# A change to a kernel

A Trainium2 kernel in raw Bass. Each change is traced through the code before it is run; then its result is given, and at the end why.

## The inputs

From the reference program:

~~~python
D_MODEL = 1024
BATCH = 1
SEQ = 256
DEPTH = 1
PLE_DIM = 256
CONV_WIDTH = D_MODEL // 2
CONV_HEADS = 8
CONV_K = 3
SGU_WIDTH = D_MODEL // 2
SGU_HEADS = 8
SGU_HEAD_DIM = SGU_WIDTH // SGU_HEADS
CHUNK = 128
MIX_WIDTH = CONV_WIDTH + SGU_WIDTH
IN_PROJ_WIDTH = 3 * CONV_WIDTH + 2 * SGU_WIDTH
N_GROUPS = 4
EXPERTS_PER_GROUP = 8
TOP_K_INNER = 2
D_EXPERT = D_MODEL // 2
EPS = 1e-6
CHUNK_2 = 64
CONV_DIM = D_MODEL // 2
CONV_WIDTH_2 = 31
N_HEADS = 8
HEAD_DIM = 64
ATT_DIM = N_HEADS * HEAD_DIM
QBLOCK = 128
D_FF = ((8 * D_MODEL + 3 * 256 - 1) // (3 * 256)) * 256
IN_COLS = 2 * CONV_DIM + 3 * ATT_DIM + 2 * D_MODEL
_drawn_inputs = setup_inputs
def setup_inputs(seed=0):
    out = dict(first_inputs(seed))
    for name, value in second_inputs(seed + 1).items():
        if name != "x":
            out[name + "_2"] = value
    return out
def setup_inputs(seed=0):
    import zlib
    import numpy as np
    out = dict(_drawn_inputs(seed))
    spreads = {}
    factors = {'b_group': 2.791,
     'b_router': 3.754,
     'g_ple': 6.17,
     'conv_ln_b_2': 5.093,
     'b_conv_branch_2': 2.992}
    for name, (base, spread) in spreads.items():
        noise = np.random.default_rng([zlib.crc32(name.encode()), seed]).standard_normal(out[name].shape)
        drawn = base * np.exp(spread * noise) if base else spread * noise
        out[name] = __import__('jax').numpy.asarray(drawn.astype(out[name].dtype))
    for name, factor in factors.items():
        out[name] = (out[name] * factor).astype(out[name].dtype)
    return out
~~~

## The kernel

This version passes the check below. Parts that the changes do not touch are left out, as marked.

~~~python
from contextlib import ExitStack
import numpy as np
import concourse.bass as bass
from concourse import mybir
F32 = mybir.dt.float32
R32 = mybir.dt.float32r
I32 = mybir.dt.int32
ALU = mybir.AluOpType
ACT = mybir.ActivationFunctionType
AX = mybir.AxisListType.X
M, ADD, SUB, MAX = ALU.mult, ALU.add, ALU.subtract, ALU.max
T = 256
# ... lines 13 to 36 left out
def stream():
# ... lines 38 to 40 left out
    out += [("ab", 0), ("cb", 0)] + [("out2", i) for i in range(2)]
    out += [("fup", i) for i in range(11)] + [("fdn", i) for i in range(6)]
    return out
class Sig:
# ... lines 45 to 53 left out
    def at(self, *key):
        return self.sem, self.n[key if len(key) != 1 else key[0]]
    def up(self, *key):
        key = key if len(key) != 1 else key[0]
        assert self.earlier is None or self.earlier.done == len(self.earlier.keys), (key, self.earlier.keys)
        assert self.done < len(self.keys) and self.keys[self.done] == key, (key, self.keys[self.done:self.done + 1])
        self.done += 1
        return self.sem, 1
# ... lines 62 to 64 left out
    def up(self):
        self.n += 1
        return self.sem, 1
    def at(self):
        return self.sem, self.n
def build(nc, dr, out_ap):
    ctx = ExitStack()
    with ctx:
# ... lines 73 to 90 left out
        ps = [ctx.enter_context(nc.psum_tensor(f"ps{i}", [128, 512], F32)) for i in range(8)]
# ... lines 92 to 118 left out
        s_half, l_second, l_xT2 = sem("half"), sem("l_second"), sem("l_xT2")
# ... lines 120 to 131 left out
        WH = nc.alloc_sbuf_tensor_at("wh", [128, 8, 1024], R32, offset=ring_at + 16 * SLOT)
        WL = nc.alloc_sbuf_tensor_at("wl", [128, 8, 1024], R32, offset=ring_at + 24 * SLOT)
# ... lines 134 to 136 left out
        P = ([("in1", 0, j) for j in range(4)] + [("in1", 1, i) for i in range(2)]
# ... lines 138 to 142 left out
             + [("ab", 0, j) for j in range(8)] + [("cb", 0, j) for j in range(8)]
# ... lines 144 to 146 left out
             + [("fdn", k, 0) for k in range(16, 22)] + [("fdn", "half")] + [("fdn", k, 1) for k in range(16, 22)])
        proj = sig("proj", P)
        def freed_by(i):
            (name, n), j = pieces[i]
            if name in ("ab", "cb"):
                return proj.at(name, 0, 2 * j + 1)
            if name == "fdn":
                return proj.at(name, 4 * n + j, 1)
            if name == "out1" or (name, n) in (("in1", 1), ("in2", 4)):
                return proj.at(name, n, 1)
            return proj.at(name, n, j)
        hi = sig("hi", range(len(pieces)))
        lo = sig("lo", range(len(pieces)))
        def piece_view(v, name):
            if name == "fdn":
                return v
            return v.rearrange("p (c n) -> p c n", c=4 if name in ("cb", "ab") else 8)
        def raw_piece(i):
            (name, n), j = pieces[i]
            w = slot(name, n)
            if name == "fdn":
                return w[:, j * 1024:j * 1024 + 1024]
            if name == "pgate":
                return piece_view(w[:, j * 1024:j * 1024 + 1024], name)
            w = 256 * j if name in ("cb", "ab") else 128 * j, w
            return piece_view(w[1], name)[:, :, w[0]:w[0] + (256 if name in ("cb", "ab") else 128)]
        def wh(i):
            return piece_view(WH[:, i % 8, :], pieces[i][0][0])
        def wl(i):
            return piece_view(WL[:, i % 8, :], pieces[i][0][0])
        def quarter(name, x):
            if x == 3:
                return loaded("pgate", 0)
            return l_quarter[name][x]
        def last_in(k):
            return order[max(x for x in range(N1) if place[x][0] == k)]
        gu = sig("gu", [(q, k) for q in range(NP) for k in "gu"])
        dn = sig("dn", [(q, n) for q in range(NP) for n in range(2)])
        ppm = sig("ppm", range(4))
        def emptied(name, n):
            if name in ("g", "u"):
                return [gu.at(n // 2, name)]
            if name == "d":
                return [dn.at(n // 2, 1)]
            return [lo.at(max(i for i, (key, _) in enumerate(pieces) if key == (name, n)))]
        split_to = {"act": 0, "dve": 0}
        def split_hi(e, n):
            for i in range(split_to["act"], min(n, len(pieces))):
                (name, m), j = pieces[i]
                if i == 1:
                    e.wait_ge(l_second, 16)
                elif i == 2:
                    e.wait_ge(s_half, 16)
                elif (name, m) == ("pgate", 0):
                    e.wait_ge(*quarter("pgate", j))
                elif j == 0:
                    e.wait_ge(*loaded(name, m))
                if FIRST <= i < FIRST + 8 and i % 4 == 0:
                    for k in ((4, 6) if i % 8 < 4 else (5, 7)):
                        e.wait_ge(*emptied(*last_in(k))[0])
                elif i >= 8:
                    e.wait_ge(*freed_by(i - 8))
                e.activation(wh(i), raw_piece(i), ACT.Copy).then_inc(*hi.up(i))
            split_to["act"] = max(split_to["act"], min(n, len(pieces)))
        def split_lo(e, n):
            for i in range(split_to["dve"], min(n, len(pieces))):
                e.wait_ge(*hi.at(i))
                e.tensor_tensor(wl(i), raw_piece(i), wh(i), SUB).then_inc(*lo.up(i))
# ... lines 215 to 227 stand in the diff
                between()
            e.wait_ge(*lo.at(i))
            for c in range(cn):
                k = mm(e, out, wl(i)[:, c, s], xh[:, c, :], False, c == cn - 1)
            k.then_inc(*proj.up(name, n, j if sub is None else 2 * j + sub))
        def four(e, outs, name, n, xh, xl, ready, first=None, at=None, rounded_rows=None):
            i0 = n_piece[(name, n), 0]
            for j in range(4):
                e.wait_ge(*hi.at(i0 + j))
                if first is None:
                    e.wait_ge(*lo.at(i0 + j))
            if first is not None:
                for c in range(8):
                    e.wait_ge(*first.at(c))
                    for j in range(4):
                        mm(e, outs[j], wh(i0 + j)[:, c, :], xh[:, c, :], c == 0, False)
                for j in range(4):
                    e.wait_ge(*lo.at(i0 + j))
                    for c in range(8):
                        mm(e, outs[j], wl(i0 + j)[:, c, :], xh[:, c, :], False, False)
                if at is not None:
                    at(e, 8)
            for c in range(8):
                if rounded_rows is not None:
                    for d in ([0, 1] if c == 0 else [c + 1] if c < 7 else []):
                        e.wait_ge(*rounded_rows.at(d))
                        for j in range(4):
                            mm(e, outs[j], wh(i0 + j)[:, d, :], xh[:, d, :], d == 0, False)
                            mm(e, outs[j], wl(i0 + j)[:, d, :], xh[:, d, :], False, False)
                e.wait_ge(*ready.at(c))
                for j in range(4):
                    if first is None and rounded_rows is None:
                        mm(e, outs[j], wh(i0 + j)[:, c, :], xh[:, c, :], c == 0, False)
                        mm(e, outs[j], wl(i0 + j)[:, c, :], xh[:, c, :], False, False)
                    k = mm(e, outs[j], wh(i0 + j)[:, c, :], xl[:, c, :], False, c == 7)
                    if c == 7:
                        k.then_inc(*proj.up(name, n, j))
                if first is None and at is not None:
                    at(e, c)
        def four_late(e, outs, name, n, xh, xl, ready, at):
            i0 = n_piece[(name, n), 0]
            for j in range(4):
                e.wait_ge(*hi.at(i0 + j))
            for c in range(8):
                e.wait_ge(*ready.at(c))
                for j in range(4):
                    mm(e, outs[j], wh(i0 + j)[:, c, :], xh[:, c, :], c == 0, False)
                    mm(e, outs[j], wh(i0 + j)[:, c, :], xl[:, c, :], False, False)
                at(e, c)
            for j in range(4):
                e.wait_ge(*lo.at(i0 + j))
                for c in range(8):
                    k = mm(e, outs[j], wl(i0 + j)[:, c, :], xh[:, c, :], False, c == 7)
                k.then_inc(*proj.up(name, n, j))
        def wide(e, out, name, n, i, xh, xl, ready=None, halves=(range(8),)):
            i0 = n_piece[(name, n), 0]
            sl = slice(i * 128, i * 128 + 128)
# ... lines 285 to 291 stand in the diff
                    mm(e, out, xl[:, c, sl], vh[:, :, c, :], False, False)
# ... lines 293 to 299 stand in the diff
            n = len(ready)
            for c in range(n):
                e.wait_ge(*ready[c])
                k = mm(e, out, w, src[:, c, :], c == 0, c == n - 1)
            k.then_inc(*means.up(key))
        means = sig("means", ["r1", "r3", "r5", "r4", "mu", "var", "r6", "r7"])
        roots = sig("roots", ["r1", "rt", "vv", "r2", "r3", "r45", "r4", "rs", "r6", "r7", "o0", "o1"])
        recips = sig("recips", ["r1", "rt", "vv", "r2", "r3", "r45", "rs", "r4", "r7", "r6", "o0", "o1"])
        def root(e, key, dst, src, squared=0):
            e.activation(dst, src, ACT.Sqrt, bias=eps[:, squared:squared + 1]).then_inc(*roots.up(key))
        def recip(e, key, dst):
            e.wait_ge(*roots.at(key))
            e.reciprocal(dst, dst).then_inc(*recips.up(key))
        vc, ac = Chain(sem("dve_steps")), Chain(sem("act_steps"))
        l_xT, l_vec, l_xk, l_bb, l_ws, l_cst, l_wr, l_pT, l_lb, l_gb = (
            sem("l_" + n) for n in ("xT", "vec", "xk", "bb", "ws", "cst", "wr", "pT", "lb", "gb"))
        s_out = sem("s_out")
        l_quarter = {"g": ((l_xT, 48), (l_vec, 48), (l_xk, 64)), "u": ((l_cst, 48), (l_wr, 48), (l_pT, 48)),
                     "d": ((l_lb, 48), (l_bb, 160), (l_ws, 80)), "pgate": ((s_half, 32), (l_second, 32), (l_xT2, 32))}
        XT = A(0, 8, 256)
        XK = A(2048, 2, 1024)
        SQ0 = A(6144, 8, 256)
        WS = A(8192, 8, 256)
        PP = A(4096, 8, 256)
        o = 12288
        VG = A(o, 2, 512)
        UG = A(o + 1024, 4, 256)
        Z = A(o + 2048, 4, 258)
        CR = A(o + 3080, 4, 256)
        BB = A(o + 4104, 4, 128)
        PT = A(o + 4864, 2, 256)
        PPW = A(o + 2560, 2, 1024)
        SM = A(o + 5384, 720)
        R2B = A(9216, 256)
        R1B = A(9472, 256)
        XGH, XGL = rounded("in_h", 10240, 8, 256), rounded("in_l", 0, 8, 256)
        MIXH, MIXL = rounded("mix_h", 6144, 8, 256), rounded("mix_l", 4096, 8, 256)
        LB = SM[:, 0:36]
        RT, VS, VM, VV, R2 = (SM[:, x:x + 2] for x in (40, 42, 44, 46, 48))
        R2P = SM[:, 704:708].rearrange("p (n i) -> p n i", n=2)
        wsv = WS[:, 0:4, :].rearrange("p a (h t) -> p (a h) t", h=2)
        made = sig("made", ["eps", "ones", "zpad", "gsq", "gpre"])
        xg_h = sig("x_hi", range(8))
        sq0_v, sq0_a, sq0_p = sig("sq0_v", [0, 2]), sig("squares", [4, 6]), sig("sq0_p", range(1, 8, 2))
        xg = sig("x_lo", range(8))
        u_ = sig("u", range(4))
        gelu_u = sig("gelu_u", range(4))
        gelu_v = sig("gelu_v", range(2))
        vn = sig("vn", range(2))
        msk = sig("msk", [0])
        cgate = sig("cgate", range(4))
        zx = sig("zx", range(4))
        conv = sig("conv", range(4))
        sgu = sig("sgu", range(4))
        mixed = sig("mixed", range(4))
        mix_h = xg_h.then([0, 1, 4, 5, 6, 7, 2, 3])
        bgate = sig("bgate", range(4))
        mix = xg.then([0, 1, 4, 5, 6, 7, 2, 3])
        wrg = sig("wrg", range(8))
        x1 = sig("x1", [(0, 0), (0, 1), (1, 0), (1, 1)])
        turned = sig("turned", range(4))
# ... lines 361 to 381 left out
        def mixer_pe(e):
# ... lines 383 to 390 left out
            three(e, ps[3][:, 0:256], "in1", 0, 0, XGH, XGL, xg)
            for j in range(1, 4):
                three(e, ps[3 + j][:, 0:256], "in1", 0, j, XGH, XGL)
            for i in range(2):
                wide(e, ps[i][:, :], "in1", 1, i, XGH, XGL)
            for j in range(4):
# ... lines 397 to 401 left out
                three(e, ps[b][:, 0:256], "in1", 2, j, XGH, XGL)
            for j in range(4):
                e.wait_ge(*u_.at(j))
                three(e, ps[3 + j][:, 0:256], "in1", 3, j, XGH, XGL)
# ... lines 406 to 414 left out
            for j in range(4):
                e.wait_ge(*cgate.at(j))
                three(e, ps[CB[j]][:, 0:256], "in1", 4, j, XGH, XGL)
# ... lines 418 to 452 left out
        def mixer_dve(e):
# ... lines 454 to 478 left out
            for j in range(4):
                e.wait_ge(*proj.at("in1", 0, j))
                e.tensor_tensor(UG[:, j, :], ps[3 + j][:, 0:256], R1B, M).then_inc(*u_.up(j))
                split_lo(e, j + 6)
            recip(e, "rt", RT)
            split_lo(e, 12)
            e.wait_ge(*gelu_v.at(1))
            e.tensor_scalar(VM, VS, -1.0 / 512, None, M).then_inc(*vc.up())
            e.wait_ge(*vc.at())
            for i in range(2):
                e.tensor_scalar(VG[:, i, :], VG[:, i, :], VM[:, i:i + 1], None, ADD).then_inc(*xc.up(i))
            split_lo(e, 14)
            for j in range(4):
                e.wait_ge(*proj.at("in1", 2, j))
                e.tensor_tensor(CR[:, j, :], ps[CB[j]][:, 0:256], R2B, M).then_inc(*cgate.up(j))
                split_lo(e, 15 + j)
                if j == 1:
                    e.wait_ge(*vsq.at(1))
                    e.tensor_scalar(VV, VV, 1.0 / 512, None, M).then_inc(*vvar.up(0))
                    recip(e, "vv", VV)
                    e.wait_ge(*recips.at("vv"))
                    for i in range(2):
                        e.tensor_scalar(VG[:, i, :], VG[:, i, :], VV[:, i:i + 1], None, M).then_inc(*vn.up(i))
            for j in range(4):
                z = Z[:, j, 2:258]
                e.wait_ge(*proj.at("in1", 3, j))
                e.wait_ge(*cgate.at(j))
                e.tensor_tensor(z, ps[3 + j][:, 0:256], CR[:, j, :], M).then_inc(*zx.up(j))
                e.wait_ge(*zx.at(j))
                e.tensor_scalar(CR[:, j, :], z, vcol("w_conv", 8 + j), None, M).then_inc(*vc.up())
                for k in (1, 0):
                    e.wait_ge(*vc.at())
                    e.scalar_tensor_tensor(out=CR[:, j, :], in0=Z[:, j, k:k + 256], scalar=vcol("w_conv", 4 * k + j),
                                           in1=CR[:, j, :], op0=M, op1=ADD).then_inc(*vc.up())
                e.wait_ge(*vc.at())
                e.tensor_tensor(CR[:, j, :], CR[:, j, :], R1B, M).then_inc(*conv.up(j))
                split_lo(e, j + 20)
            split_lo(e, 24)
            def gated(j):
                e.wait_ge(*proj.at("in1", 4, j))
                e.tensor_tensor(CR[:, j, :], ps[CB[j]][:, 0:256], CR[:, j, :], M).then_inc(*bgate.up(j))
            def rest(c):
                src = CR[:, c, :] if c < 4 else Z[:, c - 4, 2:258]
                e.wait_ge(*mix_h.at(c))
                e.tensor_tensor(MIXL[:, c, :], src, MIXH[:, c, :], SUB).then_inc(*mix.up(c))
            gated(0)
            gated(1)
            rest(0)
            rest(1)
            e.wait_ge(l_bb, 32)
            for j in range(4):
                mj = Z[:, j, 2:258]
                mx = mj.rearrange("p (i t) -> p i t", i=2)
                e.wait_ge(*sgu.at(j))
                e.wait_ge(*conv.at(j))
                e.scalar_tensor_tensor(out=mx[:, 0, :], in0=ps[3 + j][:, 0:128], scalar=vcol("g_sgu", j),
                                       in1=BB[:, j, :], op0=M, op1=ADD).then_inc(*vc.up())
                e.scalar_tensor_tensor(out=mx[:, 1, :], in0=ps[3 + j][:, 128:256], scalar=vcol("g_sgu", j),
                                       in1=BB[:, j, :], op0=M, op1=ADD).then_inc(*vc.up())
                e.wait_ge(*vc.at())
                e.wait_ge(*gelu_u.at(j))
                e.tensor_tensor(mj, mj, UG[:, j, :], M).then_inc(*mixed.up(j))
            gated(2)
            for c in (4, 5, 6, 7, 2):
                rest(c)
            split_lo(e, 25)
            gated(3)
            split_lo(e, 26)
            rest(3)
        xc = sig("xc", range(2))
        vsq = sq0_a.then(range(2))
        vvar = sig("vvar", [0])
        def out1_dve(e):
            g = vec[:, VEC["g_final"]:VEC["g_final"] + 8]
            e.tensor_tensor(gsq[:], g, g, M).then_inc(*vc.up())
            e.wait_ge(*vc.at())
            e.tensor_scalar(gsq[:], gsq[:], EPS, 1.0 / 1024, ADD, M).then_inc(*made.up("gsq"))
            e.tensor_tensor(gpre[:], g, vec[:, VEC["pre2"]:VEC["pre2"] + 8], M).then_inc(*made.up("gpre"))
            e.wait_ge(l_wr, 16)
            for c in range(8):
                e.tensor_scalar(wr[:, c, :], wr[:, c, :], vcol("g_ffn", c), None, M).then_inc(*wrg.up(c))
            def part(n, i):
                x = XK[:, i, n * 512:n * 512 + 512]
                e.wait_ge(*proj.at("out1", n, i))
                e.tensor_tensor(x, x, ps[CB[2 * n + i]][:, :], ADD).then_inc(*x1.up(n, i))
            def copied(q):
                e.wait_ge(*turned.at(q))
                e.tensor_copy(XT[:, 2 * q:2 * q + 2, :].rearrange("p a b -> p (a b)"), ps[3 + q][:, :]).then_inc(*xT1_v.up(q))
            split_lo(e, FIRST)
            e.wait_ge(l_xk, 16)
            part(0, 0)
            part(0, 1)
            part(1, 0)
            copied(0)
            part(1, 1)
            copied(2)
            e.wait_ge(*s2.at(1, 1))
            e.tensor_tensor(R2, R2P[:, 0, :], R2P[:, 1, :], ADD).then_inc(*r2sum.up(0))
            recip(e, "r2", R2)
            x1_lo(e, 0)
        r2sum = sig("r2sum", [0])
        def mixer_act(e):
            e.preload_act_table_set("sqrt_and_others")
            e.wait_ge(l_vec, 16)
            for c in range(8):
                if c % 4 == 0:
                    e.wait_ge(l_xT2 if c else l_xT, 16)
                e.activation(XGH[:, c, :], XT[:, c, :], ACT.Copy, scale=vcol("g_mix", c)).then_inc(*xg_h.up(c))
                if c in (4, 6):
                    e.activation(SQ0[:, c, :], XT[:, c, :], ACT.Square).then_inc(*sq0_a.up(c))
            split_hi(e, 4)
            e.wait_ge(*made.at("eps"))
            e.wait_ge(*means.at("r1"))
            root(e, "r1", R1B, ps[2][:, 0:256])
            split_hi(e, 8)
            e.wait_ge(l_xk, 16)
            for i in range(2):
                if i:
                    e.wait_ge(*ac.at())
                e.activation(VG.rearrange("p a b -> p (a b)"), XK[:, i, :], ACT.Square, scale=1.0 / 32,
                             accum_out=RT[:, i:i + 1]).then_inc(*ac.up())
            e.wait_ge(*ac.at())
            root(e, "rt", RT, RT)
            for j in range(4):
                e.wait_ge(*u_.at(j))
                e.activation(UG[:, j, :], UG[:, j, :], ACT.Gelu_apprx_tanh).then_inc(*gelu_u.up(j))
            split_hi(e, 12)
            e.wait_ge(*recips.at("rt"))
            for i in range(2):
                e.wait_ge(*proj.at("in1", 1, i))
                e.activation(VG[:, i, :], ps[i][:, :], ACT.Gelu_apprx_tanh, scale=RT[:, i:i + 1],
                             accum_out=VS[:, i:i + 1]).then_inc(*gelu_v.up(i))
            split_hi(e, 16)
# ... lines 612 to 655 left out
        at = [50]
# ... lines 657 to 679 left out
        cb = comb.rearrange("p i g e -> p i (g e)")
# ... lines 681 to 779 left out
        def combine_dve(e):
# ... lines 781 to 802 left out
            for i in range(2):
                e.tensor_scalar(GW[:, i, :, 1], cb[:, i, :], R2[:, i:i + 1], None, M)
                k = e.tensor_scalar(GW[:, i, :, 0], cb[:, i, :], 0.0, R2[:, i:i + 1], M, ADD)
# ... lines 806 to 842 left out
        def moe_pe(e):
            def gather(g):
# ... lines 845 to 847 left out
                for k in range(4):
# ... lines 849 to 855 left out
                    for y in range(2):
                        c = 2 * k + y
                        for i in range(2):
                            for v in (X1H, X1L):
                                z = mm(e, ps[2 + k % 2][:, y * 256:y * 256 + 256], v[:, i, c * 128:c * 128 + 128], SB[:, i, :],
                                       i == 0 and v is X1H, i == 1 and v is X1L)
# ... lines 862 to 898 left out
            def half(q, key):
# ... lines 900 to 976 left out
            for q in range(NP):
# ... lines 978 to 981 left out
                half(q, "g")
                if q == 0:
                    weigh(0)
                half(q, "u")
# ... lines 986 to 994 left out
        def moe_dve(e):
# ... lines 996 to 1030 left out
            def rest(q, n):
                e.wait_ge(*yh.at(q, n))
                h, l = parted(q, n)
                e.tensor_tensor(l[:, :], ps[5 + n][:, :], h[:, :], SUB).then_inc(*yl.up(q, n))
# ... lines 1035 to 1048 left out
            for q in range(NP):
# ... lines 1050 to 1063 left out
                rest(q, 0)
                if q < NP - 1:
                    add(q, 0)
                    rest(q, 1)
                else:
                    rest(q, 1)
# ... lines 1070 to 1156 left out
        def over_dve(e):
# ... lines 1158 to 1168 left out
            e.tensor_tensor(CO, CO, cb, M).then_inc(*ov_in.up("kept"))
# ... lines 1170 to 1236 left out
        def added(e, out, ready, steps):
            e.wait_ge(*ready.at(7))
# ... lines 1239 to 1243 left out
        def ple_pe(e):
# ... lines 1245 to 1247 left out
            for j in range(4, 8):
                if j == 7:
                    e.wait_ge(*recips.at("r3"))
                three(e, ps[j][:, 0:256], "pgate", 1, j - 4, XPH, XPL)
# ... lines 1252 to 1286 left out
        def ple_dve(e):
# ... lines 1288 to 1294 left out
            def scale(j):
                e.wait_ge(*proj.at("pgate", j // 4, j % 4))
# ... lines 1297 to 1375 left out
        def taps_dve(e, n):
            for j, k in todo["dve"][:n]:
                src = CU[:, j, k:k + 256]
                if k == 0:
                    e.tensor_scalar(CA[:, j, :], src, dw(j, k), vcol("dw_b", j), M, ADD).then_inc(*tap_v.up(j, k))
                else:
                    e.wait_ge(*tap_v.at(j, k - 1))
                    e.scalar_tensor_tensor(out=CA[:, j, :], in0=src, scalar=dw(j, k), in1=CA[:, j, :], op0=M,
                                           op1=ADD).then_inc(*tap_v.up(j, k))
            del todo["dve"][:n]
        def taps_act(e, n):
            for k in todo["act"][:n]:
                if k is not None:
# ... lines 1389 to 1446 left out
        def softplus_dve(e, h):
            e.wait_ge(*s_ln.at(h))
            e.scalar_tensor_tensor(out=AB[h % 4], in0=ps[2 + h % 4][:, 0:384], scalar=0.0, in1=AB[h % 4], op0=MAX,
                                   op1=ADD).then_inc(*s_sp.up(h))
# ... lines 1451 to 1453 left out
        def in2_pe(e):
# ... lines 1455 to 1463 left out
            for j in range(4):
                e.wait_ge(*(scaled.at(4 + j) if j < 3 else roots.at("r45")))
                three(e, ps[4 + j][:, 0:256], "in2", 1, j, H5H, H5L)
# ... lines 1467 to 1469 left out
            for j in range(4):
                e.wait_ge(*(gs_in.at(j) if j < 3 else r4m.at(0)))
                three(e, ps[j][:, 0:256], "in2", 2, j, H5H, H5L)
            for j in range(4):
                e.wait_ge(*glu.at(j))
                three(e, ps[4 + j][:, 0:256], "in2", 3, j, H5H, H5L)
# ... lines 1476 to 1485 left out
        def in2_act(e):
            e.wait_ge(*means.at("r5"))
            root(e, "r45", R45, ps[7][:, 0:256], squared=1)
            e.preload_act_table_set("sigmoid_and_others")
            split_hi(e, IN2 + 12)
            for j in range(4):
                e.wait_ge(*gs_in.at(j))
                e.activation(GS[:, j, :], GS[:, j, :], ACT.Sigmoid).then_inc(*gs_sig.up(j))
            e.preload_act_table_set("natural_log_exp_and_others")
            split_hi(e, IN2 + 14)
            for x, (dst, at) in enumerate(((IDR[:, :], C_ID), (NMR[:, :], C_NM))):
                if x == 0:
                    for was in emptied(*last_in(8)):
                        e.wait_ge(*was)
                e.activation(dst, cst[:, at:at + 128], ACT.Copy).then_inc(*masks.up(x))
            e.wait_ge(*means.at("r4"))
            e.activation(R4, ps[3][:, 0:256], ACT.Copy).then_inc(*r4m.up(0))
            for j in range(8):
                split_hi(e, IN2 + 15 + j)
                if j == 0:
                    e.wait_ge(*tap_v.at(3, 0))
                taps_act(e, 1)
                if j == 6:
                    softplus_act(e, 0)
            softplus_act(e, 1)
            split_hi(e, IN2 + 23)
            weights_act(e, 0)
            split_hi(e, IN2 + 24)
            taps_act(e, 3)
            e.wait_ge(*rc.at(0))
            for i in range(2):
                e.wait_ge(*proj.at("in2", 4, i))
                e.activation(VT[:, i, :], ps[i][:, :], ACT.Copy, scale=RC[:, i:i + 1]).then_inc(*vv.up(i))
                if i == 0:
                    weights_act(e, 1)
                    softplus_act(e, 2)
                    taps_act(e, 3)
            softplus_act(e, 3)
        def in2_dve(e):
            recip(e, "r45", R45)
            e.wait_ge(*recips.at("r45"))
            for j in range(4):
                e.wait_ge(*proj.at("in2", 0, j))
                e.tensor_tensor(GS[:, j, :], ps[j][:, 0:256], R45, M).then_inc(*gs_in.up(j))
            split_lo(e, IN2 + 8)
            added(e, SUM4, sq4, sum4)
            split_lo(e, IN2 + 10)
            for j in range(4):
                e.wait_ge(*gs_sig.at(j))
                e.tensor_tensor(GS[:, j, :], GS[:, j, :], R45, M).then_inc(*gs_.up(j))
            e.wait_ge(*sum4.at("all"))
            e.memset(CU[:, :, 0:30], 0.0).then_inc(*cpad.up(0))
            for j in range(4):
                e.wait_ge(*proj.at("in2", 1, j))
                e.wait_ge(*gs_.at(j))
                e.tensor_tensor(CU[:, j, 30:286], ps[4 + j][:, 0:256], GS[:, j, :], M).then_inc(*glu.up(j))
                split_lo(e, IN2 + 4 + j + 7)
            e.wait_ge(*glu.at(3))
            e.wait_ge(*cpad.at(0))
            e.tensor_scalar(CA[:, 3, :], CU[:, 3, 0:256], dw(3, 0), vcol("dw_b", 3), M, ADD).then_inc(*tap_v.up(3, 0))
            for j in range(4):
                e.wait_ge(*proj.at("in2", 2, j))
                e.scalar_tensor_tensor(out=QT[:, j, :], in0=ps[j][:, 0:256], scalar=0.125, in1=R45, op0=M,
                                       op1=M).then_inc(*q_.up(j))
# ... lines 1550 to 1567 stand in the diff
            taps_dve(e, 6)
        def att_pe(e):
            for g in range(16):
                n, j = chunks[g]
                if g % 2 == 0:
                    e.wait_ge(*(vv.at(g // 2) if g < 4 else sg_in.at(g // 2 - 2)))
                three(e, ps[g // 2 % 2][:, g % 2 * 256:g % 2 * 256 + 256], "in2", 5 + n, j, H5H, H5L)
                if g in (1, 5):
                    scores(e, 2 + g // 4)
                if g in (0, 2, 4, 6, 8, 10):
                    suffix(e, 2 + g // 2)
                if g in (1, 4, 8, 12):
                    values(e, (1, 4, 8, 12).index(g))
        def att_dve(e):
            def gate(z):
                n, j = chunks[2 * z + 1]
                dst, jj = (SGC if n < 2 else SGA), 4 * (n % 2) + j - 1
                e.wait_ge(*proj.at("in2", 5 + n, j))
                e.tensor_tensor(dst[:, jj:jj + 2, :], ps[z % 2][:, :].rearrange("p (a b) -> p a b", a=2),
                                R45.unsqueeze(1).to_broadcast([128, 2, 256]), M).then_inc(*sg_in.up(z))
            def rest(j):
                e.wait_ge(*at_h.at(j))
                e.tensor_tensor(ATL[:, j, :], ps[6 + j % 2][:, 0:256], ATH[:, j, :], SUB).then_inc(*at_l.up(j))
            for g in range(16):
                if g and g % 2 == 0:
                    gate(g // 2 - 1)
                split_lo(e, IN2 + 20 + min(g, 14) + 7)
                if g in (3, 6, 10, 14):
                    rest((3, 6, 10, 14).index(g))
                if g == 0:
                    softplus_dve(e, 3)
                taps_dve(e, 3)
                if g in (2, 4, 6, 8):
                    softplus_dve(e, 3 + g // 2)
            gate(7)
            taps_dve(e, 1000)
        def att_act(e):
            def rounded_part(j):
                e.wait_ge(*s_val.at(2 * j + 1))
                e.activation(ATH[:, j, :], ps[6 + j % 2][:, 0:256], ACT.Copy).then_inc(*at_h.up(j))
            for g in range(16):
                if g in (1, 3, 5, 7, 9, 11):
                    weights_act(e, 2 + g // 2)
                if g in (2, 4, 6, 8):
                    softplus_act(e, 3 + g // 2)
                if g in (2, 5, 9, 13):
                    rounded_part((2, 5, 9, 13).index(g))
                split_hi(e, IN2 + 20 + g + 7)
                taps_act(e, 1)
            taps_act(e, 1000)
        def att_pool(e):
            for k in range(1, 31):
                e.wait_ge(*tap_a.at(k))
                e.wait_ge(*(tap_p.at(k - 1) if k > 1 else tap_v.at(3, 0)))
                e.tensor_tensor(CA[:, 3, :], CA[:, 3, :], TP[:, k % 4, :], ADD).then_inc(*tap_p.up(k))
        TMP = A(6144, 4, 256)
        RS = A(6144 + 1280, 256)
        CAH, CAL = rounded("ca_h", 4096, 4, 256), rounded("ca_l", 5120, 4, 256)
        MGH, MGL = rounded("mg_h", 8192, 8, 256), rounded("mg_l", 10240, 8, 256)
        AB0, CB0 = n_piece[("ab", 0), 0], n_piece[("cb", 0), 0]
        ca_c = sig("ca_c", range(4))
        ca_sq = sq4.then(range(4))
        ca_n = sig("ca_n", range(4))
        ca_s = sig("ca_s", range(4))
        sg = sig("sg", [1, 0])
        ca_h = at_h.then(range(4))
        ca_l = at_l.then(range(4))
        ma = sig("ma", range(8))
        mc = sig("mc", range(8))
        mg = sig("mg", range(8))
        mg_h = ca_h.then(range(8))
        mg_l = ca_l.then(range(8))
        CBK, CBW = (0, 1, 5, 6, 4, 7, 2, 3), (None, None, 3, 4, 2, 5, 6, 7)
        def merge_pe(e):
            def branch(j):
                if j >= 6:
                    e.wait_ge(*ma.at(j - 6))
                three(e, ps[2 + j % 6][:, 0:256], "ab", 0, j // 2, ATH, ATL, cn=4, sub=j % 2)
            e.wait_ge(*sg_in.at(6))
            for c in (3, 0, 1, 2):
                e.wait_ge(*(tap_v.at(c, 30) if c < 3 else tap_p.at(30)))
                k = mm(e, ps[0][:, 0:256], inv512, CA[:, c, :], c == 3, c == 2)
            k.then_inc(*means.up("mu"))
            e.wait_ge(*at_l.at(3))
            branch(0)
            e.wait_ge(*sg_in.at(7))
            mean(e, ps[1][:, 0:256], TMP, inv512, [ca_sq.at(x) for x in range(4)], "var")
            for j in range(1, 8):
                branch(j)
# ... lines 1657 to 1663 stand in the diff
            e.wait_ge(*proj.at("in2", 8, 3))
            for x in range(4):
                e.wait_ge(*ca_c.at(x))
                e.activation(TMP[:, x, :], CA[:, x, :], ACT.Square).then_inc(*ca_sq.up(x))
            split_hi(e, AB0 + 8)
            e.wait_ge(*means.at("var"))
            root(e, "rs", RS, ps[1][:, 0:256])
            for n, v in ((1, SGA), (0, SGC)):
                v = v.rearrange("p a b -> p (a b)")
                if n:
                    e.wait_ge(*sg_in.at(7))
                e.activation(v, v, ACT.Sigmoid).then_inc(*sg.up(n))
            for x in range(4):
                e.wait_ge(*ca_n.at(x))
                e.activation(CA[:, x, :], CA[:, x, :], ACT.Silu, scale=vcol("ln_g", x),
                             bias=vcol("ln_b", x)).then_inc(*ca_s.up(x))
            for x in range(4):
                e.wait_ge(*ca_s.at(x))
                e.activation(CAH[:, x, :], CA[:, x, :], ACT.Copy).then_inc(*ca_h.up(x))
            e.preload_act_table_set("sqrt_and_others")
            split_hi(e, OUT2 + 4)
            for j in range(8):
                e.wait_ge(*mg.at(j))
                if j == 0:
                    e.wait_ge(*ca_l.at(3))
                e.activation(MGH[:, j, :], SGC[:, j, :], ACT.Copy).then_inc(*mg_h.up(j))
        def merge_dve(e):
            e.wait_ge(*means.at("mu"))
            e.wait_ge(*tap_p.at(30))
            for x in range(4):
                if x < 3:
                    e.wait_ge(*tap_v.at(x, 30))
                e.tensor_tensor(CA[:, x, :], CA[:, x, :], ps[0][:, 0:256], SUB).then_inc(*ca_c.up(x))
            split_lo(e, AB0 + 8)
            recip(e, "rs", RS)
            e.wait_ge(*recips.at("rs"))
            for x in range(4):
                e.wait_ge(*ca_c.at(x))
                e.tensor_tensor(CA[:, x, :], CA[:, x, :], RS, M).then_inc(*ca_n.up(x))
            e.wait_ge(*sg.at(1))
            for j in range(8):
                e.wait_ge(*proj.at("ab", 0, j))
                e.tensor_tensor(SGA[:, j, :], SGA[:, j, :], ps[2 + j % 6][:, 0:256], M).then_inc(*ma.up(j))
                if j == 5:
                    for x in range(4):
                        e.wait_ge(*ca_h.at(x))
                        e.tensor_tensor(CAL[:, x, :], CA[:, x, :], CAH[:, x, :], SUB).then_inc(*ca_l.up(x))
            split_lo(e, OUT2 + 4)
            e.wait_ge(*sg.at(0))
            for j in range(8):
                e.wait_ge(*proj.at("cb", 0, j))
                e.scalar_tensor_tensor(out=SGC[:, j, :], in0=ps[CBK[j]][:, 0:256], scalar=vcol("b_cb", j),
                                       in1=SGC[:, j, :], op0=ADD, op1=M).then_inc(*mc.up(j))
                e.wait_ge(*mc.at(j))
                e.wait_ge(*ma.at(j))
                e.tensor_tensor(SGC[:, j, :], SGC[:, j, :], SGA[:, j, :], ADD).then_inc(*mg.up(j))
                if j:
                    e.wait_ge(*mg_h.at(j - 1))
                    e.tensor_tensor(MGL[:, j - 1, :], SGC[:, j - 1, :], MGH[:, j - 1, :], SUB).then_inc(*mg_l.up(j - 1))
            e.wait_ge(*mg_h.at(7))
            e.tensor_tensor(MGL[:, 7, :], SGC[:, 7, :], MGH[:, 7, :], SUB).then_inc(*mg_l.up(7))
# ... lines 1725 to 1739 left out
        up = mg_l.then(range(8))
        sq7 = sq6.then(range(8))
        def out2_pe(e):
            e.wait_ge(*mc.at(3))
            four(e, [ps[MB[j]][:, 0:256] for j in range(4)], "out2", 0, MGH, MGL, mg_l)
            for j in range(4, 8):
                e.wait_ge(*(mx.at(0) if j == 7 else mc.at(j + 1)))
                three(e, ps[MB[j]][:, 0:256], "out2", 1, j - 4, MGH, MGL)
# ... lines 1748 to 1754 left out
        def out2_act(e):
            split_hi(e, OUT2 + 8)
            for jj in range(8):
                n, j = jj // 4, jj % 4
                e.wait_ge(*proj.at("out2", n, j))
# ... lines 1760 to 1831 left out
        before = {u: uses[n - 7] if n >= 7 else None for n, u in enumerate(uses)}
# ... lines 1833 to 1843 left out
        def emptied_bank(e, use):
            old = before[use]
            if old is not None:
# ... lines 1847 to 1851 left out
        def up_pe(e):
            for use in uses[:4]:
                emptied_bank(e, use)
            four(e, [ps[bank[use]][:, 0:256] for use in uses[:4]], "fup", 0, XUH, XUL, up, rounded_rows=up_h)
            for jj in range(2, 22):
                s, j = jj // 2, jj % 2
                for z, key in enumerate("gu"):
                    emptied_bank(e, (key, jj))
                    three(e, ps[bank[key, jj]][:, 0:256], "fup", s, 2 * j + z, XUH, XUL)
# ... lines 1861 to 1896 left out
        def up_dve(e):
            for jj in range(22):
# ... lines 1899 to 1903 left out
                e.wait_ge(*proj.at("fup", s, 2 * j))
# ... lines 1905 to 1907 left out
                e.wait_ge(*proj.at("fup", s, 2 * j + 1))
# ... lines 1909 to 1922 left out
        def down_pe(e):
            def part(k, x):
                name, n = "fdn", k // 4
                i = n_piece[(name, n), k % 4]
                sl = slice(x * 128, x * 128 + 128)
# ... lines 1928 to 1930 left out
                for h in range(2):
                    b, r = ps[2 * x + h][:, :], WH[:, i % 8, h * 512:h * 512 + 512]
                    mm(e, b, FFH[:, k, sl], r, k == 0, False)
                    mm(e, b, ffl(k)[:, sl], r, False, False)
                e.wait_ge(*lo.at(i))
                for h in range(2):
                    b, r = ps[2 * x + h][:, :], WL[:, i % 8, h * 512:h * 512 + 512]
                    z = mm(e, b, FFH[:, k, sl], r, False, k == 21)
                z.then_inc(*proj.up(name, k, x))
# ... lines 1940 to 1948 left out
            for h in range(2):
                b = ps[2 + h][:, :]
                for k in range(16, 22):
                    i = n_piece[("fdn", k // 4), k % 4]
                    for v in (WH, WL):
                        r = v[:, i % 8, h * 512:h * 512 + 512]
                        z = mm(e, b, FFH[:, k, 128:256], r, False, k == 21 and v is WL)
                        if v is WH:
                            mm(e, b, ffl(k)[:, 128:256], r, False, False)
                    if h:
                        z.then_inc(*proj.up("fdn", k, 1))
                    elif k == 21:
                        z.then_inc(*proj.up("fdn", "half"))
        def down_act(e):
# ... lines 1963 to 1965 left out
            e.wait_ge(*proj.at("fup", 10, 3))
            for i in range(2):
                for n in range(2):
                    e.wait_ge(*(proj.at("fdn", "half") if (i, n) == (1, 0) else proj.at("fdn", 21, i)))
# ... lines 1970 to 1978 left out
        def down_dve(e):
# ... lines 1980 to 1982 left out
            for i in range(2):
                rr = SM2[:, 4 + i:5 + i]
                for n in range(2):
                    sl = slice(n * 512, n * 512 + 512)
# ... lines 1987 to 1989 left out
                    e.tensor_tensor(OUT[:, i, sl], ps[2 * i + n][:, :], GB[:, sl], M).then_inc(*o_n.up(i, n))
                recip(e, "o%d" % i, rr)
                e.wait_ge(*recips.at("o%d" % i))
                for n in range(2):
                    sl = slice(n * 512, n * 512 + 512)
                    e.wait_ge(*o_n.at(i, n))
                    e.scalar_tensor_tensor(out=OUT[:, i, sl], in0=OUT[:, i, sl], scalar=rr, in1=X5[:, i, sl], op0=M,
                                           op1=ADD).then_inc(*o_.up(i, n))
        src_of = {"in1": "w_in", "out1": "w_out", "pgate": "w_pg", "in2": "w_in2", "cb": "w_cb",
                  "ab": "w_ab", "out2": "w_out2", "fup": "w_up2", "fdn": "w_dn2"}
        def loads(e):
# ... lines 2001 to 2003 left out
            for i, (name, n) in enumerate(order):
# ... lines 2005 to 2012 left out
                if (name, n) in (("d", 3), ("g", 5)):
# ... lines 2014 to 2016 left out
                    for x, c in enumerate(steps):
                        e.wait_ge(*(part.at(key, c) if c < 7 else gu.at(0, key)))
                        sl = slice(x * width, x * width + width)
                        for (a, b), to in ((other, place[i - 1][0]), ((dst, src), k)):
                            e.dma_start(a[:, sl], b[:, sl]).then_inc(
# ... lines 2022 to 2029 left out
                elif 4 <= k < 8:
                    e.wait_ge(*proj.at("out1", 1 if k in (4, 6) else 0, 1))
                elif k == 9:
                    e.wait_ge(*mix.at(3))
                    e.wait_ge(*proj.at("in1", 4, 3))
                if name in ("g", "u", "d") and n == NE - 2:
                    other = dst, src
                elif name in ("g", "u", "d") and n == NE - 1:
                    for x in range(4):
                        sl = slice(x * 1024, x * 1024 + 1024)
                        for (a, b), to in ((other, place[i - 1][0]), ((dst, src), k)):
                            e.dma_start(a[:, sl], b[:, sl]).then_inc(l_quarter[name][x][0] if x < 3 else ring_sem[to], 16)
                elif (name, n) == ("pgate", 0):
                    for x in range(4):
                        sl = slice(x * 1024, x * 1024 + 1024)
                        e.dma_start(dst[:, sl], src[:, sl]).then_inc(l_quarter[name][x][0] if x < 3 else ring_sem[k], 16)
# ... lines 2046 to 2184 left out
~~~

## The check

Each version is built for the chip and then run in the instruction-level simulator with its race detector on. The run must end, and the outputs must be finite and agree with the reference within bounds. A version can fail by a data race, a semaphore race, a deadlock, NaN or inf, wrong values, a read of memory that it has not written, or a refusal by the build. The simulator fills memory that was never written with NaN and refuses most reads of bytes that still belong to an earlier tile. The race detector takes semaphore waits and drains, with what follows from them, as order. Queue order serves between TensorE's matmuls and transposes, except in the row-tile case below; on another engine it does not order a compute instruction's write after an earlier compute instruction's read, whatever the distance. It also counts as data races, when nothing orders them, two engines on one PSUM bank and 32-partition quadrant, reads included; two matmuls from different row tiles of one tiling mode into one bank and quadrant; and two Pool instructions in which different Q7 cores both read or both write the same 16 partitions, the cores being counted from each operand's start partition. A wait on an engine's compute instruction covers its earlier compute instructions. Most reads of SBUF or PSUM bytes last written under another tensor's name are refused, padding included.

## Change 1, to the kernel above

~~~diff
--- before.py
+++ after.py
@@ -215,13 +215,22 @@
             split_to["dve"] = max(split_to["dve"], min(n, len(pieces)))
         def mm(e, o, l, r, first, final):
             return e.matmul(o, l, r, start=first, stop=final, skip_group_check=True)
-        def three(e, out, name, n, j, xh, xl, ready=None, cn=8, sub=None, between=None):
+        def three(e, out, name, n, j, xh, xl, ready=None, cn=8, sub=None, between=None, rounded_rows=None):
             i = n_piece[(name, n), j]
             s = slice(sub * 128, sub * 128 + 128) if sub is not None else slice(0, 128)
             e.wait_ge(*hi.at(i))
+            if rounded_rows is not None:
+                e.wait_ge(*lo.at(i))
+                for c in range(cn):
+                    e.wait_ge(*rounded_rows.at(c))
+                    mm(e, out, wh(i)[:, c, s], xh[:, c, :], c == 0, False)
+                    mm(e, out, wl(i)[:, c, s], xh[:, c, :], False, False)
+                for c in range(cn):
+                    e.wait_ge(*ready.at(c))
+                    k = mm(e, out, wh(i)[:, c, s], xl[:, c, :], False, c == cn - 1)
+                k.then_inc(*proj.up(name, n, j if sub is None else 2 * j + sub))
+                return
             for c in range(cn):
-                if ready is not None:
-                    e.wait_ge(*ready.at(c))
                 mm(e, out, wh(i)[:, c, s], xh[:, c, :], c == 0, False)
                 mm(e, out, wh(i)[:, c, s], xl[:, c, :], False, False)
             if between is not None:
@@ -285,7 +294,11 @@
             vh, vl = (v[:, i0 % 8:i0 % 8 + 4, :].rearrange("p j (c n) -> p j c n", c=8) for v in (WH, WL))
             e.wait_ge(*hi.at(i0 + 3))
             for h, half in enumerate(halves):
+                late = half[-1] if h else None
                 for c in half:
+                    if c == late:
+                        for d in half[:-1]:
+                            mm(e, out, xh[:, d, sl], vl[:, :, d, :], False, False)
                     if ready is not None:
                         e.wait_ge(*ready.at(c))
                     mm(e, out, xh[:, c, sl], vh[:, :, c, :], c == halves[0][0], False)
@@ -293,7 +306,7 @@
                 if h == 0:
                     for x in range(4):
                         e.wait_ge(*lo.at(i0 + x))
-                for c in half:
+                for c in half[-1:] if h else half:
                     k = mm(e, out, xh[:, c, sl], vl[:, :, c, :], False, c == halves[-1][-1])
             k.then_inc(*proj.up(name, n, i))
         def mean(e, out, src, w, ready, key):
@@ -1550,18 +1563,16 @@
                 split_lo(e, IN2 + 8 + j + 7)
                 taps_dve(e, 3)
             for j in range(4):
-                if j == 3:
-                    softplus_dve(e, 0)
                 e.wait_ge(*proj.at("in2", 3, j))
                 e.tensor_tensor(KT[:, j, :], ps[4 + j][:, 0:256], R45, M).then_inc(*k_.up(j))
+                if j >= 2:
+                    softplus_dve(e, j - 2)
                 split_lo(e, IN2 + 12 + j + 7)
                 if j < 3:
                     taps_dve(e, 3)
             e.wait_ge(*rcol.at("turned"))
             e.tensor_copy(RC, ps[4][:, 0:256].rearrange("p (i n) -> p i n", i=2)[:, :, 0]).then_inc(*rc.up(0))
-            taps_dve(e, 3)
-            softplus_dve(e, 1)
-            taps_dve(e, 3)
+            taps_dve(e, 6)
             split_lo(e, IN2 + 24)
             taps_dve(e, 12)
             softplus_dve(e, 2)
@@ -1657,7 +1668,8 @@
             for j in range(8):
                 if CBW[j] is not None:
                     e.wait_ge(*ma.at(CBW[j]))
-                three(e, ps[CBK[j]][:, 0:256], "cb", 0, j // 2, CAH, CAL, ca_l if j == 0 else None, cn=4, sub=j % 2)
+                three(e, ps[CBK[j]][:, 0:256], "cb", 0, j // 2, CAH, CAL, ca_l if j == 0 else None, cn=4, sub=j % 2,
+                      rounded_rows=ca_h if j == 0 else None)
         def merge_act(e):
             e.preload_act_table_set("sqrt_and_others")
             root(e, "r4", R4, R4)
~~~

### Trace

**1. The diff, hunk by hunk.**
- `three`: new argument `rounded_rows` with its own branch (wait `lo.at(i)`, rows by `rounded_rows`, then the `xl` rows by `ready`). In the ordinary branch the two lines `if ready is not None: e.wait_ge(*ready.at(c))` are gone. Touches `hi`, `lo`, `proj`, WH and WL.
- `wide`: for `h` above 0, the `vl` products of `half[:-1]` move ahead of the wait for the last row. The tail loop keeps only `half[-1:]`.
- `in2_dve`: `softplus_dve(e, 0)` and `(e, 1)` now follow the KT writes j = 2 and j = 3. Taps 3 + 3 become 6. Banks ps[2], ps[3]; semaphores `s_ln`, `s_sp`.
- `merge_pe`: the call `cb` j = 0 passes `rounded_rows=ca_h`. Bank ps[0], buffers CAH and CAL.

**2. The new branch of `three`, used by `cb` j = 0.**
Here cn = 4 and sub = 0, so s is 0:128.
- c = 0: wait `ca_h.at(0)`, then WH·CAH with start=True, then WL·CAH. c = 1..3 are the same with start False.
- The second loop waits `ca_l.at(0..3)` and adds WH·CAL. The stop falls at c = 3, and `proj.up("cb", 0, 0)` fires once.

All three products are present, and only one start is given in the bank. The key 2*0+0 = 0 is the next one in P after the eight `ab` keys.

Can `lo.at(i)` stall? `merge_dve` runs `split_lo(e, AB0 + 8)` before the `ab` products. With two sub-columns per piece, `ab` has four pieces and `cb` four, so CB0 is included. `ca_h` is raised by ACT after `ca_s`. `ca_l` is raised by DVE at j == 5, after `proj.at("ab", 0, 5)`, which PE issued earlier. No cycle appears.

**3. Does the earlier start at ps[0] meet a reader?**
CBK[0] = 0. The start moved from after `ca_l.at(0)` to after `ca_h.at(0)`. DVE reads ps[0] in the four `ca_c` subtractions. ACT loops over `e.wait_ge(*ca_n.at(x))` for x = 0..3 before any CAH copy, and each `ca_n` follows its `ca_c` wait. Thus `ca_h.at(0)` covers all four reads of ps[0]. The older `gate` reads of ps[0] are covered by PE's own wait on `sg_in.at(6)`. This place is ordered.

**4. `wide` with several halves.**
With h = 0, `late` is None and the tail loop covers the whole half, as before. Suppose a second half is [2, 3] (the call itself is left out).
- c = 2: wait ready 2, then the high and low products.
- c = 3: first d = 2 is multiplied by `vl`. xh row 2 has already been waited for, and `lo` for all four pieces was waited at h == 0. Then comes ready 3 with its two products.
- Tail: c = 3 only, with stop at `halves[-1][-1]`.

Every row gets exactly one `vl` product. If a second half has one element, `half[:-1]` is empty and the tail takes the single row. The sum is unchanged apart from its order.

**5. `in2_dve`: can the moved softplus stall?**
Before, softplus 0 stood at the start of j = 3, ahead of KT 3. Now it stands right after the KT write of j = 2, so it passes over `split_lo(e, IN2 + 21)` and three taps.

ACT reaches `softplus_act(e, 0)` after `split_hi(e, IN2 + 21)`. Its highest piece, IN2+20, waits `freed_by` of IN2+12, which is in2 group 3, j = 0. That product needs `lo` IN2+12 and `glu.at(0)`, both long done: the preceding loop ended at `split_lo(e, IN2 + 18)`, and j = 1 ended at IN2+20. The `lo` pieces 16 to 19 of group 4 are therefore ready too, should PE place that product first.

Softplus 1 now precedes the wait on `rcol.at("turned")`. ACT calls it after the j loop, whose last split, IN2+22, frees against IN2+13, also done. KT 3 is written before it. The scores and rcol lines in `in2_pe` are left out, so their relative place cannot be checked. Nothing printed makes score 1 depend on RC. ps[2] and ps[3] are not the banks of KT (ps[4..7]). Taps total six either way and keep list order.

**6. Who relied on the removed `ready` wait?**
The question is whether any caller still gives `ready` without `rounded_rows`. A printed one does:
`three(e, ps[3][:, 0:256], "in1", 0, 0, XGH, XGL, xg)`.
Its eighth argument is `ready=xg`, the "x_lo" signal with keys 0..7, and `rounded_rows` is None. It takes the ordinary branch, where nothing waits on `xg` any more.

By hand, i = `n_piece[("in1", 0), 0]` = 0:
- `e.wait_ge(*hi.at(0))`.
- c = 0: WH·XGH row 0, then WH·XGL row 0, with no wait.
- c = 4: the same with row 4.
- c = 7: WH·XGL row 7, still with no wait.
- Only then `e.wait_ge(*lo.at(0))`.

**7. Does another wait cover XGH and XGL?**
XGH: `mixer_act` issues all eight copies with `xg_h.up(c)` before `split_hi(e, 4)`. A wait on a compute instruction of ACT covers its earlier compute instructions, so `hi.at(0)` orders XGH.

XGL: `mixer_act` writes no XGL row. Those rows are signalled by `xg` from another engine, in left-out lines. `hi.at(0)` follows the ACT copy of piece 0, which waits for a weight load and not for `xg`. `lo.at(0)` comes after all eight reads, so it cannot order them even if the same engine raised it.

Does the r1 mean order it? It consumes SQ0 and the squares. XGL starts at offset 0, on the bytes of XT (`A(0, 8, 256)`). The squares read XT, so a row of XGL must be written after its square. A wait on a row's own square therefore does not cover that row's later overwrite. The left-out lines 383 to 390 could hold an `xg` wait, but the passing code's own per-row wait stood here, and nothing printed replaces it.

**8. What shows first?**
PE reads XGL rows 0..7 with no order against their writers, a read-after-write race. Because XT lies under XGL, a row reached really early would be a read of bytes last written under another name. However, ACT does the whole piece 0 copy, 1024 elements wide, after XGH row 7. The writer has that time to finish its rows, so an actually stale row is less likely than the unordered pair, which exists on every schedule.

**9. Weighing.**
Steps 2 to 5 close on the printed lines. Step 6 stays open: the `xg` wait of the first in1 product is gone, and neither `hi.at(0)` nor the later `lo.at(0)` supplies it. The forecast is a data race on XGL at the start of the mixer, well before the merge and attention parts. A refused read of another tensor's bytes is the second possibility, if the writers lag.

Verdict before the run: it fails with a data race (chance of passing: 7 in 100).

### Result

The version failed with a data race.

~~~text
RaceCondition: Single-core race (core 0)
READ(in_l_53) without proper synchronization with prior op WRITE(in_l_53) which is DVE instruction #11, but this READ is only synchronized with DVE instructions through #10.
Prior Instruction I-10219 : DVE TensorScalarPtr wait:S[x_hi]>=3 out=[dt.float32r@in_l_53_set+512:[[2048, 128], [1, 256]]] in=[dt.float32@arena_set+512:[[22528, 128], [1, 256]], dt.float32@vec_set+2:[[216, 128], [1, 1]], dt.float32r@in_h_52_set+512:[[2048, 128], [1, 256]]] op0=AluOpType.mult reverse0=False op1=AluOpType.subtract reverse1=False apply_transpose=False is_tensor_scalar_addr=False is_scalar_tensor_tensor=True is_tensor_tensor_scan=False negate_second_output=False  update:S[x_lo]++1
Current Instruction I-107 :  PE Matmult out=[dt.float32@ps3_set:[[512, 128], [1, 256]]] in=[dt.float32r@in_l_53_set+512:[[2048, 128], [1, 256]], dt.float32r@wh_50_set+256:[[8192, 128], [1, 128]]] start_tensor_calc=False stop_tensor_calc=False tile_size=(128, 128) tile_position=(0, 0) 
~~~

## Trying a fix

Step 6 found it: PE's matmul I-107 reads row 2 of `in_l_53` (offset +512) into ps3 against `wh_50`, ordered with DVE only through #10, while DVE #11, raising `x_lo`, writes that row. The per-row wait on `ready` must return to the ordinary branch.

~~~diff
--- before.py
+++ after.py
@@ -232,4 +232,6 @@
                 return
             for c in range(cn):
+                if ready is not None:
+                    e.wait_ge(*ready.at(c))
                 mm(e, out, wh(i)[:, c, s], xh[:, c, :], c == 0, False)
                 mm(e, out, wh(i)[:, c, s], xl[:, c, :], False, False)
~~~

With the wait back, row c of XGL is read only after `xg.at(c)`, as in the passing kernel, and callers without `ready` are unaffected. The `rounded_rows` branch returns earlier and keeps its own waits. The remaining risk is a fault this early race hid: the moved softplus calls in `in2_dve` meet left-out PE lines, and `wide` is called from left-out places. Both traced clean on printed lines, so a pass is likelier. Chance of passing: 82 in 100.

The patched version passed the check.

The run confirms that the missing row wait was the fault; the patched version was not run on a chip. The two restored lines cure it and give back the order of the passing kernel, no more. They give up only the deletion in `three`; the other hunks stay, though no run tested them alone. The printed calls of `three` show no other place to mend, since `cb` j = 0 waits `ca_l` in its own branch.

## Why change 1 failed

The deciding rule, that engines run independently and are ordered only by semaphores, comes from the Trainium skill's architecture overview, which calls unsynced concurrent access a real hazard. Before the change, `ready.at(c)` protected each row. A chip would be exposed too: `XGL` lies on the bytes of `XT`, so an early matmul would take x values for remainders. Whether timing would hide this was not tried.

The trace in hindsight. Step 6 decided it, by asking which caller still gave `ready` without `rounded_rows`; step 7 showed that `hi.at(0)` covers XGH only. Step 8 is false in "PE reads XGL rows 0..7 with no order against their writers": the message has PE ordered with DVE through #10 and first objects at row 2, so rows 0 and 1 drew no report. Step 7 left open whether lines 383 to 390 held an `xg` wait; the result settles that nothing there covers row 2. Steps 4 and 5 rested partly on left-out lines, the `halves` argument and the scores and `rcol` lines, so step 9 says too much in "Steps 2 to 5 close on the printed lines". The patched version keeps the changes to `wide`, the softplus order and `cb`, and its pass supports those steps in the simulator.

To carry over. When a wait is removed from a shared helper, list every caller that relied on it, and find what else orders each access that the wait guarded with the other engine's access to the same bytes.
